# A change to a kernel

A Trainium2 kernel in raw Bass. Each change is traced through the code before it is run; then its result is given, and at the end why.

## The inputs

From the reference program:

~~~python
D_MODEL = 2048
BATCH = 1
SEQ = 256
DEPTH = 2
CHUNK = 64
N_META = 16
N_MIXERS = 2
N_S5_LAYERS = (DEPTH + 1) // 2
N_ATT_LAYERS = DEPTH // 2
EPS = 1e-6
S5_WIDTH = D_MODEL // 2
S5_GROUP = 16
S5_GROUPS = S5_WIDTH // S5_GROUP
S5_STATE = 64
DT_MIN = 1e-3
DT_MAX = 1e-1
HEAD_DIM = 64
N_HEADS = D_MODEL // HEAD_DIM
N_KV = N_HEADS // 8
GQA = N_HEADS // N_KV
Q_WIDTH = N_HEADS * HEAD_DIM
KV_WIDTH = N_KV * HEAD_DIM
WINDOW = 128
WINDOW_CHUNKS = WINDOW // CHUNK
REL_BUCKETS = 32
REL_MAX_DIST = 128
D_FF = 4 * D_MODEL
kernel_name = "hybrid_s5_swa_sink_streaming_trunk"
~~~

The reference program's inputs, by name, type and shape:

~~~text
x: float32 [1, 256, 2048]
meta_tokens: float32 [16, 2048]
norm_mix_gain: float32 [2, 2048]
norm_mlp_gain: float32 [2, 2048]
s5_w_in: float32 [1, 2048, 1024]
s5_log_dt: float32 [1, 64]
s5_a_re: float32 [1, 64, 64]
s5_a_im: float32 [1, 64, 64]
s5_b_re: float32 [1, 64, 64, 16]
s5_b_im: float32 [1, 64, 64, 16]
s5_c_re: float32 [1, 64, 16, 64]
s5_c_im: float32 [1, 64, 16, 64]
s5_d: float32 [1, 1024]
s5_w_glu: float32 [1, 1024, 1024]
s5_b_glu: float32 [1, 1024]
s5_w_out: float32 [1, 1024, 2048]
attn_w_qkv: float32 [1, 2048, 2560]
attn_q_gain: float32 [1, 64]
attn_k_gain: float32 [1, 64]
attn_sinks: float32 [1, 32]
attn_w_o: float32 [1, 2048, 2048]
rel_bias_table: float32 [32, 32]
mlp_w1: float32 [2, 2048, 8192]
mlp_w2: float32 [2, 8192, 2048]
~~~

## The kernel

This version passes the check below. Parts that the changes do not touch are left out, as marked.

~~~python
import math
from contextlib import ExitStack
import numpy as np
import concourse.bass as bass
from concourse import mybir
F32, F32R, I32 = mybir.dt.float32, mybir.dt.float32r, mybir.dt.int32
ACT, ALU, AX = mybir.ActivationFunctionType, mybir.AluOpType, mybir.AxisListType
D, NMETA, SEQ = 2048, 16, 256
L = NMETA + SEQ
KT = D // 128
EPS = 1e-6
WIDTH, GROUPS, GCH, STATE = D // 2, 64, 16, 64
CT = WIDTH // 128
PAIRS = GROUPS // 2
CHUNKS = L // 2
# ... lines 16 to 20 left out
H_IN, H_GLU, H_OUT, H_MLP0 = 0, 16, 24, 40
# ... lines 22 to 35 left out
V_GAIN, V_D, V_BGLU, V_QG, V_KG, NVEC = 0, 64, 72, 80, 81, 82
# ... lines 37 to 39 left out
def shape_constants():
# ... lines 41 to 52 left out
    far = np.log(np.maximum(n, 1).astype(np.float32) / np.float32(8)) / np.float32(math.log(16))
# ... lines 54 to 57 left out
def trunk(nc, x, meta, g_mix, g_mlp, w_in, log_dt, a_re, a_im, b_re, b_im, c_re, c_im, d_skip,
# ... lines 59 to 62 left out
    def sem(name):
        if name not in sems:
            sems[name] = ctx.enter_context(nc.semaphore(name))
        return sems[name]
    def sb(name, shape, dt=F32):
        return ctx.enter_context(nc.sbuf_tensor(name, shape, dt))
    def at(offset, name, shape, dt=F32):
        with ExitStack() as st:
# ... lines 71 to 76 stand in the diff
        h = sb("h", [128, KT, L])
        raw = sb("raw", [128, RING, 2, 512])
        whi = sb("whi", [128, RING, 2, 512], F32R)
        wlo = sb("wlo", [128, RING, 2, 512], F32R)
        cst = sb("cst", [128, 6, 128])
        vecs = sb("vecs", [128, NVEC])
        hbglu = sb("hbglu", [128, 8])
        sinkb = sb("sinkb", [128, NH])
        var = sb("var", [128, L])
        rs0 = sb("rs0", [128, L])
        rstd = sb("rstd", [128, L])
        acc = ctx.enter_context(nc.psum_tensor("acc", [128, 8, 512], F32))
        ident, ones, block64 = cst[:, 0, :], cst[:, 1, :], cst[:, 2, :]
        mask2, mask32 = cst[:, 3, :], cst[:, 4, :]
        steps, mask8 = cst[:, 5, 0:25], cst[:, 5, 32:40]
        HG, A0, AR = 0, 34816, 52224
        hg_hi = at(HG, "hg_hi", [128, KT, L], F32R)
        hg_lo = at(HG + 17408, "hg_lo", [128, KT, L], F32R)
        a_hi = at(A0, "a_hi", [128, CT, L], F32R)
        a_lo = at(A0 + 8704, "a_lo", [128, CT, L], F32R)
        rbuf = at(AR, "rbuf", [128, 4, L])
        asq = at(AR + 4352, "asq", [128, 4, L])
# ... lines 99 to 103 left out
        craw = at(AR + 17408, "craw", [128, 2, CT, 128])
# ... lines 105 to 110 left out
        wb = at(AR, "wb", [128, CT, 2, 2, 128])
        ca = at(AR + 17408, "ca", [128, 2, 2, CT, 128])
        bp = at(AR + 33792, "bp", [128, 2, 2, PAIRS * 32])
        cc = at(AR + 50176, "cc", [128, 2, CT, 128])
        cosb = at(AR + 58368, "cosb", [128, PAIRS, CHUNKS])
        sinb = at(A0, "sinb", [128, PAIRS, CHUNKS])
        kd = at(AR + 75776, "kd", [128, 2, CT, 128])
        bt = at(AR + 75776, "bt", [128, 2, GCH, PAIRS])
        btmp = at(AR + 75776 + 4096, "btmp", [128, 1024])
        bc = [at(A0 + 4096 * k, f"bc{k}", [128, 2, PAIRS, GCH]) for k in range(2)]
        prm = at(AR + 83968, "prm", [128, 24, PAIRS])
        angs = at(AR, "angs", [128, PAIRS, 25])
# ... lines 123 to 139 stand in the diff
        bias_m = at(AR + 34816, "bias_m", [128, 2, NH, NMETA])
        qn = at(AR + 38912, "qn", [128, 4, SEQ])
        kk = at(AR + 43008, "kk", [128, NKV, 2, KEYS - 128 + CHUNK + SEQ])
        pnw = at(AR + 53760, "pnw", [128, HEADS, 128])
        pnm = at(AR + 57856, "pnm", [128, HEADS, NMETA])
# ... lines 145 to 151 left out
        ksq = at(AR, "ksq", [128, 2, L])
        kv_ = at(AR + 2176, "kv_", [128, 2, L])
        ky = at(AR + 4352, "ky", [128, 2, L])
        vw = at(A0, "vw", [128, NC, NKV, HD])
        vm = at(A0 + 4096, "vm", [128, NKV, HEADS, HD])
        kvb = at(A0 + 12288, "kvb", [128, 4, L])
        o_hi = at(HG, "o_hi", [128, KT, SEQ], F32R)
        o_lo = at(HG + 17408, "o_lo", [128, KT, SEQ], F32R)
        hg3_hi = at(AR + 17408, "hg3_hi", [128, KT, L], F32R)
        hg3_lo = at(AR + 34816, "hg3_lo", [128, KT, L], F32R)
        gained = [(hg_hi, hg_lo)] * 3 + [(hg3_hi, hg3_lo)]
        out_rows = at(HG, "out_rows", [128, 2, D])
        bias_dram = nc.dram_tensor("bias_by_distance", (NH, NREL), F32, kind="Internal").ap()
        s_raw = [sem(f"raw_landed{k}") for k in range(RING)]
        block = ctx.enter_context(nc.Block())
        def half(h0, i):
            return h0 if i is None else h0 + 32 * i
        def load_half(sp, h0, i, src):
            if h0 >= RING:
                sp.wait_ge(sem("lo_split"), half(h0 - RING + 1, i))
            sp.dma_start(raw[:, h0 % RING, :, :], src).then_inc(s_raw[h0 % RING], 16)
        def split_hi(act, h0, i=None):
            k = h0 % RING
            n = 16 * (h0 // RING + 1)
            act.wait_ge(s_raw[k], n if i is None else n + 16 * (32 // RING) * i)
            if h0 >= RING:
                act.wait_ge(sem("half_used"), half(h0 - RING + 1, i))
            nc.scalar.activation(whi[:, k, :, :], raw[:, k, :, :], ACT.Copy).then_inc(sem("hi_split"), 1)
        def split_lo(dve, h0, i=None):
            k = h0 % RING
            dve.wait_ge(sem("hi_split"), half(h0 + 1, i))
            nc.vector.tensor_tensor(wlo[:, k, :, :], raw[:, k, :, :], whi[:, k, :, :],
                                    ALU.subtract).then_inc(sem("lo_split"), 1)
        def mm_half(pe, h0, i, bset, xh, xl, kt, cols, first, last, packed=False):
# ... lines 186 to 195 left out
            m.then_inc(sem("half_used"), 1)
        ALLT, REAL = slice(0, L), slice(NMETA, L)
        def mm_group(pe, h0, i, g0, gi, xh, xl, halves, cols, ready=None):
            if g0 >= 2:
                pe.wait_ge(sem("group_out"), g0 - 1 if gi is None else g0 - 1 + 6 * gi)
# ... lines 201 to 204 left out
        def norm_act(act, k, g, cols, written):
            act.wait_ge(*written)
            for t in range(4 * g, 4 * g + 4):
                last = nc.scalar.activation(gained[k][0][:, t, cols], h[:, t, cols], ACT.Copy,
                                            scale=vecs[:, V_GAIN + 16 * k + t:V_GAIN + 16 * k + t + 1])
# ... lines 210 to 212 left out
            nc.scalar.activation(sqb[:, :, cols], h[:, 4 * g:4 * g + 4, cols],
                                 ACT.Square).then_inc(sem("sq_ready"), 1)
# ... lines 215 to 234 left out
        def link(ins):
            chain[0] += 1
            ins.then_inc(sem("dve_chain"), 1)
            nc.vector.wait_ge(sem("dve_chain"), chain[0])
# ... lines 239 to 251 left out
        def norm_rstd_act(act, k, cols):
# ... lines 253 to 255 left out
            nc.scalar.activation(rs0[:, cols], rs0[:, cols], ACT.Exp, scale=-0.5).then_inc(sem("rs0_ready"), 1)
        STAT_BANK = [7, 4 * ((G_MLP0 + 1) % 2), 4 * ((G_QKV + 1) % 2), 4 * ((G_MLP1 + 1) % 2)]
        def mlp_pe(pe, H, G, layer, c, cols):
# ... lines 259 to 261 left out
            for g in range(2):
                def ready(j):
                    if c == 0 and g == 0 and j % 2 == 0:
                        pe.wait_ge(sem("hg_ready"), 4 * k + j // 2 + 1)
                    if c == 0 and g == 0 and j == 6:
                        pe.wait_ge(sem("group_out"), g0)
# ... lines 268 to 276 left out
        def mlp1_pe(pe, c):
            h0, g0 = H_MLP1 + 32 * c, G_MLP1 + 6 * c
            for g in range(2):
                def ready(j):
                    if c == 0 and g == 0 and j % 2 == 0:
                        pe.wait_ge(sem("hg_ready"), 12 + j // 2 + 1)
                    if c == 0 and g == 0 and j == 6:
                        pe.wait_ge(sem("group_out"), g0)
# ... lines 285 to 288 left out
            for g in range(4):
                bank = 4 * ((g0 + 2 + g) % 2)
                pe.wait_ge(sem("group_out"), g0 + 1 + g)
# ... lines 292 to 297 left out
                for j in range(4):
# ... lines 299 to 302 left out
                    for t in range(2):
                        for tb in range(2):
                            rows = slice(128 * tb, 128 * tb + 128)
# ... lines 306 to 309 left out
                    m.then_inc(sem("half_used"), 1)
# ... lines 311 to 325 left out
                    dve.wait_ge(sem("half_used"), half(h0 + j + 1, i))
# ... lines 327 to 333 left out
                            op0=ALU.max, op1=ALU.mult).then_inc(sem("group_out"), 1)
                    else:
                        g = ends - 2
                        dve.wait_ge(sem("group_out"), g0 + ends - 5 if i is None else g0 + ends - 5 + 6 * i)
# ... lines 338 to 343 left out
                            nc.vector.tensor_copy(dst, src).then_inc(sem("group_out"), 1)
                        else:
                            nc.vector.tensor_tensor(dst, dst, src, ALU.add).then_inc(sem("group_out"), 1)
# ... lines 347 to 352 left out
        def mlp_act(act, H, G, layer, c, i, cols, last_chunk):
            h0, g0 = (H + 32 * c, G + 6 * c) if i is None else (H, G)
            n = cols.stop - cols.start
            for j in range(32):
# ... lines 357 to 361 left out
                if ends in (0, 1):
                    cnt = 16 * layer + ends + (2 * c if i is None else 2 * i)
                    act.wait_ge(sem("group_out"), g0 + ends + 1 if i is None else g0 + ends + 1 + 6 * i)
                    if layer or c or ends or i is not None:
                        act.wait_ge(sem("a_ready"), cnt)
                    nc.scalar.activation(asq[:, :, 0:n], rbuf[:, :, 0:n], ACT.Square).then_inc(sem("a_sq_ready"), 1)
                    act.wait_ge(sem("a_sq_ready"), cnt + 1)
                    nc.scalar.activation(a_hi[:, 4 * ends:4 * ends + 4, 0:n], asq[:, :, 0:n],
                                         ACT.Copy).then_inc(sem("a_hi_ready"), 1)
                if last_chunk and ends is not None and ends >= 2 and layer == 0:
                    norm_act(act, 2, ends - 2, ALLT, (sem("group_out"), g0 + ends + 1))
# ... lines 373 to 378 left out
        def scale_c(eng, tt, lnk, power, re, im, done):
# ... lines 380 to 391 left out
            tt(o, o, t, ALU.subtract).then_inc(done, 1)
        @block.sync
        def _(sp):
            for tb in range(2):
                sp.dma_start(xs[:, tb, :], x[0, 128 * tb:128 * tb + 128, :]).then_inc(sem("x_landed"), 16)
# ... lines 397 to 423 left out
            for g in range(4):
                sp.wait_ge(sem("group_out"), G_MLP1 + 44 + g + 1)
# ... lines 426 to 429 left out
        def _(pe):
# ... lines 431 to 433 left out
            for b in range(4):
                if b == 1:
                    pe.wait_ge(sem("vec_landed"), 16 * 10)
                    tr(acc[:, 6, 0:NVEC], vrow[:, :], ident[0:NVEC, 0:NVEC]).then_inc(sem("start_tr"), 1)
# ... lines 438 to 462 left out
            def c_tr(q, bank):
                for t in range(4):
                    m = tr(acc[:, bank, 128 * t:128 * t + 128], craw[:, q // 2, 4 * (q % 2) + t, :], ident)
# ... lines 466 to 476 left out
            mm_group(pe, H_IN, None, G_IN, None, hg_hi, hg_lo, 8, ALLT, ready_in0)
            pe.wait_ge(sem("par_out"), 7)
            pe.wait_ge(sem("var_ready"), 1)
            mm_group(pe, H_IN + 8, None, G_IN + 1, None, hg_hi, hg_lo, 8, ALLT)
            pe.wait_ge(sem("bp_ready"), 2)
            for k in range(4):
                if k % 2 == 0:
                    pe.wait_ge(sem("group_out"), k // 2 + 1)
                for i in range(CT):
                    m = tr(acc[:, 2 * k + i // 4, 128 * (i % 4):128 * (i % 4) + 128],
# ... lines 487 to 501 stand in the diff
                    pe.wait_ge(sem("v_read"), i)
# ... lines 503 to 510 stand in the diff
            def s5_out(i):
                bank = 4 + i % 2
                if i == 0:
                    pe.wait_ge(sem("kd_ready"), 1)
                if i >= 2:
                    pe.wait_ge(sem("y_read"), i - 1)
                for r, power, s in ((0, 0, 0), (1, 1, 0), (1, 0, 1)):
                    nc.tensor.matmul(acc[:, bank, CHUNKS * r:CHUNKS * (r + 1)], kd[:, power, i, :],
# ... lines 519 to 550 stand in the diff
                def ready(j):
                    if g == 0 and j % 2 == 0:
                        pe.wait_ge(sem("z_ready"), j // 2 + 1)
                mm_group(pe, H_OUT + 4 * g, None, G_OUT + g, None, a_hi, a_lo, 4, ALLT, ready)
            for c in range(8):
                mlp_pe(pe, H_MLP0, G_MLP0, 0, c, ALLT)
            def kv_stats():
                pe.wait_ge(sem("group_out"), G_QKV + 1)
                pe.wait_ge(sem("ksq_ready"), 1)
                pe.wait_ge(sem("v_spread"), 1)
                for t in range(2):
                    nc.tensor.matmul(acc[:, 4 + t, 0:L], block64, ksq[:, t, :], start=True, stop=True)
                    for c in range(NC):
                        tr(acc[:, 6 + t, 128 * c:128 * c + 128],
                           vpad[:, t, NMETA + CHUNK * c:NMETA + CHUNK * c + 128], ident)
                    m = tr(acc[:, 4 + t, 384:512], vmd[:, t, :, :].rearrange("p a b -> p (a b)"), ident)
# ... lines 567 to 594 left out
            def turn_probs(s):
# ... lines 596 to 603 left out
                tr(acc[:, 6, 128:256], pnm[:, :, :].rearrange("p a b -> p (a b)"),
                   ident).then_inc(sem("t_ready"), 1)
            def values(s):
# ... lines 607 to 610 left out
                for par in range(2):
                    rows = slice(64 * par, 64 * par + 64)
# ... lines 613 to 635 left out
            for g in range(5):
# ... lines 637 to 640 left out
                if g >= 1:
                    pe.wait_ge(sem("group_out"), G_QKV + g)
                if g == 2:
                    pe.wait_ge(sem("kv_read"), 1)
                def ready(j):
                    if g == 0 and j % 2 == 0:
                        pe.wait_ge(sem("hg_ready"), 8 + j // 2 + 1)
                    if g == 0 and j == 6:
                        pe.wait_ge(sem("group_out"), G_QKV)
# ... lines 650 to 661 left out
            for k, (g, j) in enumerate(WO_ORDER):
                if j == 0:
                    if g == 0:
                        pe.wait_ge(sem("group_out"), G_WO)
                    if g == 1:
                        pe.wait_ge(sem("s_read"), 8)
                    if g == 2:
                        pe.wait_ge(sem("group_out"), G_WO + 1)
# ... lines 670 to 677 left out
        def _(act):
            act.dma_start(cst[:, :, :], consts.rearrange("p (a b) -> p a b", a=6)).then_inc(sem("cst_landed"), 16)
            rows = [(16 * k, (g_mix, g_mlp)[k % 2][k // 2].rearrange("(a b) -> a b", b=128)) for k in range(4)]
# ... lines 681 to 692 left out
            for part, b in enumerate((b_re, b_im)):
                act.dma_start(braw[:, part, :], b[0].rearrange("(q g) p c -> q (g p c)", g=2)).then_inc(sem("b_landed"), 16)
            for part, c in enumerate((c_re, c_im)):
                for dup in range(2):
                    act.dma_start(craw[:, part, :, 64 * dup:64 * dup + 64],
                                  c[0].rearrange("(i g) c p -> (g c) i p", i=CT)).then_inc(sem("c_landed"), 16)
            act.dma_start(sinkb[:, :], bass.AP(sinks.tensor, sinks.offset, [[0, 128], [1, NH]])).then_inc(sem("sink_landed"), 16)
# ... lines 700 to 705 left out
            def turns(src, dst_half, dst_full, ready, done):
                act.wait_ge(sem(ready), 1)
                nc.scalar.activation(dst_full, src, ACT.Sin, scale=SIN_FULL)
                nc.scalar.activation(dst_half, src, ACT.Sin, scale=SIN_FULL / 2).then_inc(sem(done), 1)
            def spread_b(power):
                act.wait_ge(sem("bc_ready"), 2 * power + 2)
                for part in range(2):
                    for g in range(2):
                        ps = slice(64 * g, 64 * g + 64)
                        op = nc.scalar.activation(
                            bp[ps, power, part, :].rearrange("p (q g c) -> p q g c", g=2, c=GCH)[:, :, g, :],
                            bc[power][ps, part, :, :], ACT.Copy)
                op.then_inc(sem("bp_ready"), 1)
            for j in range(12):
                split_hi(act, j + RING)
                if j == 5:
                    norm_rstd_act(act, 0, ALLT)
                if j == 9:
                    spread_b(0)
                if j == 11:
# ... lines 726 to 741 stand in the diff
                nc.scalar.activation(sinb[:, q, :], cosb[:, q, :], ACT.Sin, scale=SIN_FULL)
                nc.scalar.activation(cosb[:, q, :], cosb[:, q, :], ACT.Sin, scale=SIN_FULL / 2).then_inc(sem("angle_sines"), 1)
# ... lines 744 to 770 stand in the diff
                    g = j // 4
                    act.wait_ge(sem("half_used"), H_GLU + j + 1)
                    if g:
                        act.wait_ge(sem("z_ready"), g)
                    for n in range(4):
                        last = nc.scalar.activation(rbuf[:, n, :], acc[:, 4 * ((G_GLU + g) % 2) + n, 0:L], ACT.Tanh,
                                                    scale=0.5, bias=hbglu[:, 4 * g + n:4 * g + n + 1])
                    last.then_inc(sem("glu_tanh"), 1)
                    act.wait_ge(sem("group_out"), G_GLU + g + 1)
                    nc.scalar.activation(a_hi[:, 4 * g:4 * g + 4, :], rbuf[:, :, :], ACT.Copy,
                                         scale=0.5).then_inc(sem("z_hi_ready"), 1)
            for j in range(16):
                split_hi(act, H_OUT + j + RING)
                if j % 4 == 3:
                    norm_act(act, 1, j // 4, ALLT, (sem("group_out"), G_OUT + j // 4 + 1))
            act.wait_ge(sem("bias_stored"), 16)
            bd = bias_dram
            for par in range(2):
                act.dma_start(bias_w[64 * par:64 * par + 64, :, :],
                              bass.AP(bd.tensor, REL0 - 2 * CHUNK + 1, [[1, 64], [NREL, NH], [1, 128]])).then_inc(sem("bias_landed"), 16)
            for pr in range(2):
                for par in range(2):
                    first = REL0 - NMETA - CHUNK * (2 * pr + par + 1) + 1
                    act.dma_start(bias_m[64 * par:64 * par + 64, pr, :, :],
                                  bass.AP(bd.tensor, first, [[1, 64], [NREL, NH], [1, NMETA]])).then_inc(sem("bias_landed"), 16)
# ... lines 796 to 799 left out
            def inverse_root(v, y, ready, n, done):
# ... lines 801 to 803 left out
                nc.scalar.activation(y, y, ACT.Exp, scale=-0.5).then_inc(sem(done), 1)
            def q_squares(n):
                act.wait_ge(sem("group_out"), G_QKV + 2 + n)
                nc.scalar.activation(qsq[:, :, :], qn[:, :, :], ACT.Square).then_inc(sem("qsq_ready"), 1)
# ... lines 808 to 818 left out
            def turned(s):
# ... lines 820 to 822 left out
                nc.scalar.activation(ptm[:, :].rearrange("p (c q) -> p c q", q=CHUNK)[:, :, ::-1],
                                     acc[:, 6, 128:256].rearrange("p (c q) -> p c q", q=CHUNK),
                                     ACT.Copy).then_inc(sem("pt_ready"), 1)
            def out_rows(s):
                n, pr = s // 2, s % 2
                act.wait_ge(sem("o_made"), s + 1)
                nc.scalar.activation(o_sb[:, 4 * n:4 * n + 4, 128 * pr:128 * pr + 128],
                                     acc[:, 7, :].rearrange("p (t q) -> p t q", t=4), ACT.Copy).then_inc(sem("o_out"), 1)
            def out_hi(n):
                act.wait_ge(sem("o_out"), 2 * n + 2)
                if n == 0:
                    act.wait_ge(sem("half_used"), H_WO)
                nc.scalar.activation(o_hi[:, 4 * n:4 * n + 4, :], o_sb[:, 4 * n:4 * n + 4, :],
                                     ACT.Copy).then_inc(sem("o_hi_ready"), 1)
# ... lines 837 to 847 left out
            for j in range(40):
# ... lines 849 to 856 left out
                if j == 7:
                    act.wait_ge(sem("group_out"), G_QKV + 1)
                    nc.scalar.activation(ksq[:, :, :], kvb[:, 0:2, :], ACT.Square).then_inc(sem("ksq_ready"), 1)
# ... lines 860 to 868 left out
            for j in range(32):
# ... lines 870 to 875 left out
                if j in WO_ENDS:
                    norm_act(act, 3, WO_ENDS[j], REAL, (sem("group_out"), G_WO + WO_ENDS[j] + 1))
# ... lines 878 to 882 left out
        def _(pool):
            pchain = [0]
            def plink(ins):
                pchain[0] += 1
                ins.then_inc(sem("pool_chain"), 1)
                pool.wait_ge(sem("pool_chain"), pchain[0])
            tt = nc.gpsimd.tensor_tensor
            for g in range(4):
                pool.wait_ge(sem("sq_ready"), g + 1)
                plink(tt(sqb[:, 0:2, :], sqb[:, 0:2, :], sqb[:, 2:4, :], ALU.add))
                tt(ssq[:, g, :], sqb[:, 0, :], sqb[:, 1, :], ALU.add).then_inc(sem("ssq_ready"), 1)
            pool.wait_ge(sem("par_out"), 3)
            plink(nc.gpsimd.memset(bp[:, :, :, :], 0.0))
            pool.wait_ge(sem("factor_ready"), 1)
            pool.wait_ge(sem("bias_stored"), 16)
            for power in range(2):
                src = [bt[:, k, :, :].rearrange("p c q -> p q c") for k in range(2)] if power == 0 \
                    else [bc[0][:, k, :, :] for k in range(2)]
                f = [view(P(k), [[1, PAIRS], [0, GCH]]) for k in ((FRE, FIM), (BRE, BIM))[power]]
                t = btmp[:, 0:512].rearrange("p (q c) -> p q c", c=GCH)
                for part in range(2):
                    o = bc[power][:, part, :, :]
                    tt(o, f[0], src[part], ALU.mult)
                    plink(tt(t, f[1], src[1 - part], ALU.mult))
                    tt(o, o, t, ALU.subtract if part == 0 else ALU.add).then_inc(sem("bc_ready"), 1)
                    pool.wait_ge(sem("bc_ready"), 2 * power + part + 1)
            pool.wait_ge(sem("par_out"), 7)
            pool.wait_ge(sem("stat_ready"), 1)
            scale_c(pool, tt, plink, 0, BRE, BIM, sem("ca1_ready"))
# ... lines 912 to 934 stand in the diff
            pool.wait_ge(sem("kk_half"), 1)
            for n in range(NKV):
                p = n % 2
                pool.dma_start(kk[64 * (1 - p):64 * (1 - p) + 64, n, 1 - p, :],
                               kk[64 * p:64 * p + 64, n, p, :]).then_inc(sem("kk_landed"), 16)
            for s in range(8):
# ... lines 941 to 945 left out
                tt(pnw[:, 4:8, :], e_sb[s % 2][:, 4:8, 0:128], view(rd[:, 4:8], [[1, 4], [0, 128]]), ALU.mult)
                tt(pnm[:, :, :], e_sb[s % 2][:, :, 128:KEYS], view(rd, [[1, HEADS], [0, NMETA]]),
                   ALU.mult).then_inc(sem("p_ready"), 1)
        @block.vector
        def _(dve):
            v = nc.vector
            tt, ts, stt = v.tensor_tensor, v.tensor_scalar, v.scalar_tensor_tensor
            def x_out(b):
                dve.wait_ge(sem("x_tr"), b + 1)
                v.tensor_copy(h[:, 4 * b:4 * b + 4, :], acc[:, 4 * (b % 2):4 * (b % 2) + 4, 0:L]).then_inc(sem("x_out"), 1)
            x_out(0)
            dve.wait_ge(sem("start_tr"), 1)
            v.tensor_copy(vecs[:, :], acc[:, 6, 0:NVEC]).then_inc(sem("start_out"), 1)
# ... lines 959 to 962 left out
            v.tensor_copy(prow[:, 2, :].rearrange("q (g p) -> q g p", g=2),
                          view(dtrow[:, :], [[1, 2], [0, STATE]])).then_inc(sem("dt_spread"), 1)
# ... lines 965 to 1006 left out
            def params_1():
# ... lines 1008 to 1012 left out
                tt(P(F1), P(F1), P(T0), ALU.subtract).then_inc(sem("turn_ready"), 1)
# ... lines 1014 to 1033 left out
            def params_3():
# ... lines 1035 to 1039 left out
                tt(P(MAGT), P(MAG), P(MAG), ALU.mult).then_inc(sem("square_ready"), 1)
# ... lines 1041 to 1052 left out
            def angles(k):
# ... lines 1054 to 1061 left out
                else:
                    tt(flat, flat, rnd[:, :], ALU.subtract).then_inc(sem("angle_ready"), 1)
# ... lines 1064 to 1085 left out
            dve.wait_ge(sem("half_used"), H_IN + 16)
            for g in range(2):
                tt(u[:, 4 * g:4 * g + 4, :], acc[:, 4 * g:4 * g + 4, 0:L], view(rstd[:, :], [[0, 4], [1, L]]),
                   ALU.mult).then_inc(sem("group_out"), 1)
            for k in range(4):
                dve.wait_ge(sem("wb_tr"), k + 1)
                v.tensor_copy(wb[:, :, k // 2, k % 2, :],
                              acc[:, 2 * k:2 * k + 2, :].rearrange("p b (t n) -> p (b t) n", t=4)).then_inc(sem("wb_ready"), 1)
            def cosines(k):
                dve.wait_ge(sem("half_sq"), k + 1)
                c = cosb[:, ANGLE_PART[k], :].rearrange("p q j -> p (q j)")
                ts(c, c, -2.0, 1.0, ALU.mult, ALU.add).then_inc(sem("angle_ready"), 1)
                dve.wait_ge(sem("angle_ready"), k + 2)
            cosines(0)
            def responses_out():
                dve.wait_ge(sem("kd_tr"), 1)
                dve.wait_ge(sem("ca2_ready"), 1)
                tt(kd[:, :, :, :].rearrange("p r i n -> p (r i) n"),
                   acc[:, 4:8, :].rearrange("p b (t n) -> p (b t) n", t=4),
# ... lines 1105 to 1166 stand in the diff
                    g = j // 4
                    if g:
                        dve.wait_ge(sem("z_ready"), 1)
                    dve.wait_ge(sem("g_ready"), CT)
                    link(tt(asq[:, :, :], g_hi[:, 4 * g:4 * g + 4, :], g_lo[:, 4 * g:4 * g + 4, :], ALU.add))
                    dve.wait_ge(sem("glu_tanh"), g + 1)
                    stt(out=rbuf[:, :, :], in0=rbuf[:, :, :], scalar=1.0, in1=asq[:, :, :],
                        op0=ALU.add, op1=ALU.mult).then_inc(sem("group_out"), 1)
                    dve.wait_ge(sem("z_hi_ready"), g + 1)
                    stt(out=a_lo[:, 4 * g:4 * g + 4, :], in0=rbuf[:, :, :], scalar=0.5,
                        in1=a_hi[:, 4 * g:4 * g + 4, :], op0=ALU.mult, op1=ALU.subtract).then_inc(sem("z_ready"), 1)
            def residual(G, g, cols):
                n = cols.stop - cols.start
                dst = h[:, 4 * g:4 * g + 4, cols]
                tt(dst, dst, acc[:, 4 * ((G + g) % 2):4 * ((G + g) % 2) + 4, 0:n], ALU.add).then_inc(sem("group_out"), 1)
            for j in range(16):
                if j % 4 == 3:
                    dve.wait_ge(sem("half_used"), H_OUT + j + 1)
# ... lines 1185 to 1202 left out
            def softmax_max(s):
# ... lines 1204 to 1211 left out
                tt(p[:, :, 128:KEYS], acc[:, 6, 0:128].rearrange("p (h k) -> p h k", k=NMETA),
                   view(root, [[1, HEADS], [0, NMETA]]), ALU.mult).then_inc(sem("s_read"), 1)
# ... lines 1214 to 1233 left out
            def out_low(n):
                dve.wait_ge(sem("o_hi_ready"), n + 1)
                rows = (slice(None), slice(4 * n, 4 * n + 4))
                tt(o_lo[rows], o_sb[rows], o_hi[rows], ALU.subtract).then_inc(sem("o_ready"), 1)
# ... lines 1238 to 1249 left out
            for j in range(40):
# ... lines 1251 to 1253 left out
                if j % 8 == 7:
                    dve.wait_ge(sem("half_used"), H_QKV + j + 1)
                    b = 4 * ((G_QKV + g) % 2)
                    if g == 0:
                        tt(kvb[:, :, :], acc[:, b:b + 4, 0:L], view(rstd[:, :], [[0, 4], [1, L]]),
                           ALU.mult).then_inc(sem("group_out"), 1)
                        dve.wait_ge(sem("group_out"), G_QKV + 1)
# ... lines 1261 to 1265 left out
                    else:
                        if g > 1:
                            dve.wait_ge(sem("s_ready"), 2 * g - 2)
                        tt(qn[:, :, :].rearrange("p t (c q) -> p (t c) q", q=CHUNK)[:, :, ::-1],
                           acc[:, 0:2, :].rearrange("p b (c q) -> p (b c) q", q=CHUNK),
                           view(rstd[:, REAL], [[0, 4], [1, SEQ]]), ALU.mult).then_inc(sem("group_out"), 1)
# ... lines 1272 to 1274 left out
                if j == 9:
                    dve.wait_ge(sem("kv_stat"), 1)
                    ts(kv_[:, :, :], acc[:, 4:6, 0:L], EPS, None, ALU.add).then_inc(sem("kv_mean"), 1)
# ... lines 1278 to 1299 left out
                    dve.wait_ge(sem("half_used"), H_WO + j + 1)
                    dst = h[:, 4 * g:4 * g + 4, REAL]
                    tt(dst, dst, acc[:, WO_BANK[g]:WO_BANK[g] + 2, :].rearrange("p b (t n) -> p (b t) n", t=2),
                       ALU.add).then_inc(sem("group_out"), 1)
# ... lines 1304 to 1331 left out
~~~

## The check

Each version is built for the chip and then run in the instruction-level simulator with its race detector on. The run must end, and the outputs must be finite and agree with the reference within bounds. A version can fail by a data race, a semaphore race, a deadlock, NaN or inf, wrong values, a read of memory that it has not written, or a refusal by the build. The simulator fills memory that was never written with NaN and refuses most reads of bytes that still belong to an earlier tile.

## Change 1, to the kernel above

~~~diff
--- before.py
+++ after.py
@@ -71,6 +71,14 @@
             if offset:
                 st.enter_context(nc.sbuf_tensor(f"below_{name}", [128, offset // 4], F32))
             return st.enter_context(nc.sbuf_tensor(name, shape, dt))
+    BY_CHUNK = [[1, 2], [2, CHUNKS]]
+    BOTH = [[0, 2], [1, 4 * CHUNKS]]
+    def twice(table, i):
+        return view(table[:, 4 * i:4 * i + 4, :], BOTH)
+    def by_pair(t):
+        if not isinstance(t, bass.AP):
+            t = t[:, :, :]
+        return t.rearrange("p k (a c) -> p k a c", a=4)
     def view(ap, dims):
         return bass.AP(ap.tensor, ap.offset, [list(ap.ap[0])] + [list(d) for d in dims])
     with ctx:
@@ -123,17 +131,17 @@
         angr = at(AR + 3200, "angr", [128, PAIRS, 25])
         rnd = at(A0, "rnd", [128, PAIRS * CHUNKS])
         u = at(HG, "u", [128, CT, L])
-        rot = at(HG + 8704, "rot", [128, 4, 2, CHUNKS])
-        z = [at(HG + 13056, "z0", [128, 4, 2, CHUNKS]), at(AR + 50176, "z1", [128, 4, 2, CHUNKS])]
-        bs = at(AR + 33792, "bs", [128, 4, 2, CHUNKS])
-        st = [at(AR + 33792 + 4352 * (k + 1), f"st{k}", [128, 4, 2, CHUNKS]) for k in range(2)]
-        yb = at(AR + 33792 + 13056, "yb", [128, 2, L])
-        tb = at(AR + 33792 + 15232, "tb", [128, L])
-        ghb = at(AR + 50176 + 4352, "ghb", [128, 2, L])
-        thb = at(AR + 50176 + 6528, "thb", [128, L])
+        rot = at(HG + 8704, "rot", [128, 2, 4 * CHUNKS])
+        z = [at(HG + 13056, "z0", [128, 2, 4 * CHUNKS]), at(AR + 53376, "z1", [128, 2, 4 * CHUNKS])]
+        zc = [at(AR + 33792 + 4352 * k, f"zc{k}", [128, 2, 4 * CHUNKS]) for k in range(2)]
+        zs = [at(AR + 42496, "zs0", [128, 2, 4 * CHUNKS]), at(AR + 49024, "zs1", [128, 2, 4 * CHUNKS])]
+        tb = at(AR + 46848, "tb", [128, 2, CHUNKS])
+        thb = at(AR + 47936, "thb", [128, 2, CHUNKS])
+        yb, ghb = acc[:, 0:2, 272:272 + CHUNKS], acc[:, 2:4, 272:272 + CHUNKS]
         g_hi = at(HG + 17408, "g_hi", [128, CT, L], F32R)
         g_lo = at(HG + 26112, "g_lo", [128, CT, L], F32R)
-        um = [at(HG + 17408 + 4352, "um0", [128, 4, L]), at(HG + 26112 + 4352, "um1", [128, 4, L])]
+        decay = [at(HG + 17408 + 4352 + 2176 * k, f"decay{k}", [128, 4 * CHUNKS]) for k in range(2)]
+        dg = at(HG + 26112 + 4352, "dg", [128, CT, 128])
         s_sb = [at(AR + 4608 * k, f"s_sb{k}", [128, HEADS, KEYS]) for k in range(2)]
         e_sb = [at(AR + 9216 + 4608 * k, f"e_sb{k}", [128, HEADS, KEYS]) for k in range(2)]
         bias_w = at(AR + 18432, "bias_w", [128, NH, 128])
@@ -487,15 +495,18 @@
                            bp[:, k // 2, k % 2, 128 * i:128 * i + 128], ident)
                 m.then_inc(sem("wb_tr"), 1)
             def responses():
+                pe.wait_ge(sem("dg_ready"), 1)
                 for power in range(2):
                     for i in range(CT):
+                        o = acc[:, 4 + 2 * power + i // 4, 128 * (i % 4):128 * (i % 4) + 128]
+                        if power == 0:
+                            nc.tensor.matmul(o, ident, dg[:, i, :], start=True, stop=False)
                         for part in range(2):
-                            m = nc.tensor.matmul(acc[:, 4 + 2 * power + i // 4, 128 * (i % 4):128 * (i % 4) + 128],
-                                                 bp[:, power, part, 128 * i:128 * i + 128], cc[:, part, i, :],
-                                                 start=part == 0, stop=part == 1)
+                            m = nc.tensor.matmul(o, bp[:, power, part, 128 * i:128 * i + 128], cc[:, part, i, :],
+                                                 start=power == 1 and part == 0, stop=part == 1)
                 m.then_inc(sem("kd_tr"), 1)
             def s5_in(i):
-                pe.wait_ge(sem("um_ready"), i + 1)
+                pe.wait_ge(sem("group_out"), i // 4 + 1)
                 if i == 0:
                     pe.wait_ge(sem("wb_ready"), 4)
                 else:
@@ -503,8 +514,9 @@
                 for part in range(2):
                     for r in range(2):
                         for a in range(4):
+                            rows = slice(32 * a, 32 * a + 32)
                             m = nc.tensor.matmul(acc[:, a, CHUNKS * part:CHUNKS * (part + 1)],
-                                                 wb[:, i, 1 - r, part, :], um[i % 2][:, a, r::2],
+                                                 wb[rows, i, 1 - r, part, :], u[rows, i, r::2],
                                                  start=part == 0 and r == 0, stop=r == 1,
                                                  skip_group_check=True)
                 m.then_inc(sem("v_ready"), 1)
@@ -519,32 +531,29 @@
                                      u[:, i, s::2], start=r == 0, stop=False, skip_group_check=True)
                 if i == 0:
                     pe.wait_ge(sem("ca2_ready"), 1)
-                pe.wait_ge(sem("x_ready"), i + 1)
+                pe.wait_ge(sem("zs_ready"), i + 1)
+                pe.wait_ge(sem("zc_ready"), i + 1)
                 for r in range(2):
-                    for part in range(2):
+                    for part, zz, k in ((0, zc, 0), (1, zc, 1), (1, zs, 0), (0, zs, 1)):
                         for a in range(4):
                             m = nc.tensor.matmul(
                                 acc[32 * a:32 * a + 32, bank, CHUNKS * r + 1:CHUNKS * (r + 1)],
-                                ca[:, r, part, i, 32 * a:32 * a + 32], st[i % 2][:, a, part, 0:CHUNKS - 1],
-                                start=False, stop=part == 1, skip_group_check=True)
+                                ca[:, r, part, i, 32 * a:32 * a + 32], zz[i % 2][:, k, CHUNKS * a:CHUNKS * (a + 1) - 1],
+                                start=False, stop=zz is zs and k == 1, skip_group_check=True)
                 m.then_inc(sem("y_ready"), 1)
             def glu_half(j):
                 pe.wait_ge(sem("g_ready"), 2 * j + 2)
                 mm_half(pe, H_GLU + j, None, G_GLU % 2, g_hi, g_lo, 2 * j, ALLT, j == 0, j == 3)
-            for step in range(CT + 2):
-                if step < CT:
-                    s5_in(step)
-                if step == 0:
-                    responses()
-                if step == CT:
-                    pe.wait_ge(sem("v_read"), CT)
-                    glu_half(0)
-                    glu_half(1)
-                if step == CT + 1:
-                    glu_half(2)
-                if step >= 2:
-                    s5_out(step - 2)
-            glu_half(3)
+            s5_in(0)
+            responses()
+            for i in range(CT - 1):
+                s5_in(i + 1)
+                s5_out(i)
+            pe.wait_ge(sem("v_read"), CT)
+            glu_half(0)
+            s5_out(CT - 1)
+            for j in range(1, 4):
+                glu_half(j)
             pe.wait_ge(sem("y_read"), CT)
             mm_group(pe, H_GLU + 4, None, G_GLU + 1, None, g_hi, g_lo, 4, ALLT)
             for g in range(4):
@@ -726,16 +735,17 @@
                     spread_b(1)
                 if j == 1:
                     turns(P(F1), P(SH), P(SN), "turn_ready", "turn_sines")
-            def mask_u(i):
+            def decays(i):
                 if i == 0:
                     act.wait_ge(sem("half_used"), H_IN + 16)
-                act.wait_ge(sem("group_out"), i // 4 + 1)
+                    act.wait_ge(sem("decay_zero"), 1)
+                    act.wait_ge(sem("square_ready"), 1)
                 if i >= 2:
-                    act.wait_ge(sem("v_ready"), i - 1)
+                    act.wait_ge(sem("scan_ready"), i - 1)
                 for a in range(4):
-                    op = nc.scalar.activation(um[i % 2][:, a, :], u[:, i, :], ACT.Copy,
-                                              scale=mask32[:, 32 * a:32 * a + 1])
-                op.then_inc(sem("um_ready"), 1)
+                    op = nc.scalar.activation(decay[i % 2][:, CHUNKS * a + 1:CHUNKS * (a + 1)], view(ones[:, 0:1], [[0, CHUNKS - 1]]), ACT.Copy,
+                                              scale=prm[:, MAGT, 4 * i + a:4 * i + a + 1])
+                op.then_inc(sem("decay_ready"), 1)
             def chunk_angles(k):
                 q = ANGLE_PART[k]
                 act.wait_ge(sem("angle_ready"), 1)
@@ -744,27 +754,22 @@
                 act.wait_ge(sem("angle_sines"), k + 1)
                 nc.scalar.activation(cosb[:, q, :], cosb[:, q, :], ACT.Square).then_inc(sem("half_sq"), 1)
             chunk_angles(0)
-            mask_u(0)
-            mask_u(1)
+            decays(0)
             chunk_angles(1)
-            mask_u(2)
+            decays(1)
             for j in range(12, 16):
                 split_hi(act, j + RING)
-            mask_u(3)
             for i in range(CT):
-                act.wait_ge(sem("y_read"), i + 1)
-                if i:
-                    act.wait_ge(sem("th_ready"), i)
-                nc.scalar.activation(tb[:, :], yb[:, i % 2, :], ACT.Square,
-                                     scale=math.sqrt(0.044715)).then_inc(sem("ysq_ready"), 1)
+                act.wait_ge(sem("y_ready"), i + 1)
+                y = acc[:, 4 + i % 2, 0:L].rearrange("p (r c) -> p r c", r=2)
+                nc.scalar.activation(tb[:, :, :], y, ACT.Square, scale=math.sqrt(0.044715)).then_inc(sem("ysq_ready"), 1)
+                nc.scalar.activation(yb, y, ACT.Copy).then_inc(sem("y_read"), 1)
                 act.wait_ge(sem("t_made"), i + 1)
-                if i:
-                    act.wait_ge(sem("gh_ready"), i)
-                nc.scalar.activation(thb[:, :], tb[:, :], ACT.Tanh, scale=math.sqrt(2 / math.pi)).then_inc(sem("th_ready"), 1)
-                if i + 4 < CT:
-                    mask_u(i + 4)
+                nc.scalar.activation(thb[:, :, :], tb[:, :, :], ACT.Tanh, scale=math.sqrt(2 / math.pi)).then_inc(sem("th_ready"), 1)
+                if i + 2 < CT:
+                    decays(i + 2)
                 act.wait_ge(sem("gh_ready"), i + 1)
-                nc.scalar.activation(g_hi[:, i, :], ghb[:, i % 2, :], ACT.Copy, scale=0.5).then_inc(sem("g_hi_ready"), 1)
+                nc.scalar.activation(view(g_hi[:, i, :], BY_CHUNK), ghb, ACT.Copy, scale=0.5).then_inc(sem("g_hi_ready"), 1)
             for j in range(8):
                 split_hi(act, H_GLU + j + RING)
                 if j % 4 == 3:
@@ -912,23 +917,18 @@
             pool.wait_ge(sem("ca1_ready"), 1)
             pool.wait_ge(sem("square_ready"), 1)
             scale_c(pool, tt, plink, 1, AR2, AI2, sem("ca2_ready"))
-            for i in range(CT):
-                pool.wait_ge(sem("scan_ready"), i + 1)
-                if i == 0:
-                    pool.wait_ge(sem("kd_tr"), 1)
-                    pool.wait_ge(sem("angle_ready"), 2)
+            pool.wait_ge(sem("half_used"), H_IN + 16)
+            for k in range(2):
+                op = nc.gpsimd.memset(decay[k][:, 0::CHUNKS], 0.0)
+            op.then_inc(sem("decay_zero"), 1)
+            tt(dg[:, :, :], view(ident, [[0, CT], [1, 128]]), view(vecs[:, V_D:V_D + CT], [[1, CT], [0, 128]]),
+               ALU.mult).then_inc(sem("dg_ready"), 1)
+            for i in range(CT - 1):
+                pool.wait_ge(sem("zs_ready"), i + 1)
                 if i >= 2:
                     pool.wait_ge(sem("y_ready"), i - 1)
-                if i:
-                    pool.wait_ge(sem("x_ready"), i)
-                if i == 2:
-                    pool.wait_ge(sem("angle_ready"), 3)
-                s, zz = st[i % 2], z[i % 2]
-                rotation = [[CHUNKS, 4], [0, 2], [1, CHUNKS]]
-                tt(s[:, :, :, :], zz[:, :, :, :], view(cosb[:, 4 * i:4 * i + 4, :], rotation), ALU.mult)
-                plink(tt(bs[:, :, :, :], zz[:, :, :, :], view(sinb[:, 4 * i:4 * i + 4, :], rotation), ALU.mult))
-                tt(s[:, :, 0, :], s[:, :, 0, :], bs[:, :, 1, :], ALU.subtract)
-                tt(s[:, :, 1, :], s[:, :, 1, :], bs[:, :, 0, :], ALU.add).then_inc(sem("x_ready"), 1)
+                tt(zc[i % 2][:, :, :], z[i % 2][:, :, :], twice(cosb, i),
+                   ALU.mult).then_inc(sem("zc_ready"), 1)
             pool.wait_ge(sem("g_ready"), CT)
             nc.gpsimd.memset(kk[:, :, :, :], 0.0)
             nc.gpsimd.memset(vpad[:, :, :], 0.0).then_inc(sem("kv_zero"), 1)
@@ -1105,62 +1105,68 @@
                    view(mask32, [[0, 16], [1, 128]]), ALU.mult).then_inc(sem("kd_ready"), 1)
             def rotate_in(i):
                 zz = z[i % 2]
-                bcast = [[CHUNKS, 4], [0, 2], [1, CHUNKS]]
-                vin = view(acc[:, 0:4, 0:2 * CHUNKS], [[512, 4], [CHUNKS, 2], [1, CHUNKS]])
+                vin = view(acc[:, 0:4, 0:2 * CHUNKS], [[CHUNKS, 2], [512, 4], [1, CHUNKS]])
                 dve.wait_ge(sem("v_ready"), i + 1)
                 if i:
                     dve.wait_ge(sem("scan_ready"), i)
-                tt(rot[:, :, :, :], vin, view(cosb[:, 4 * i:4 * i + 4, :], bcast), ALU.mult)
+                tt(by_pair(rot), vin, by_pair(twice(cosb, i)), ALU.mult)
                 if i >= 2:
-                    dve.wait_ge(sem("x_ready"), i - 1)
-                tt(zz[:, :, :, :], vin, view(sinb[:, 4 * i:4 * i + 4, :], bcast), ALU.mult).then_inc(sem("v_read"), 1)
+                    dve.wait_ge(sem("zc_ready"), i - 1)
+                    dve.wait_ge(sem("zs_ready"), i - 1)
+                tt(by_pair(zz), vin, by_pair(twice(sinb, i)), ALU.mult).then_inc(sem("v_read"), 1)
+            def scan(i):
+                zz = z[i % 2]
                 dve.wait_ge(sem("v_read"), i + 1)
-                tt(rot[:, :, 0, :], rot[:, :, 0, :], zz[:, :, 1, :], ALU.add)
-                link(tt(rot[:, :, 1, :], rot[:, :, 1, :], zz[:, :, 0, :], ALU.subtract))
-                for a in range(4):
-                    for part in range(2):
-                        op = v.tensor_tensor_scan(
-                            out=zz[:, a, part, :], data0=view(prm[:, MAGT, 4 * i + a:4 * i + a + 1], [[0, CHUNKS]]),
-                            data1=rot[:, a, part, :], initial=0.0, op0=ALU.mult, op1=ALU.add)
+                tt(rot[:, 0, :], rot[:, 0, :], zz[:, 1, :], ALU.add)
+                link(tt(rot[:, 1, :], rot[:, 1, :], zz[:, 0, :], ALU.subtract))
+                dve.wait_ge(sem("decay_ready"), i + 1)
+                for part in range(2):
+                    op = v.tensor_tensor_scan(out=zz[:, part, :], data0=decay[i % 2][:, :], data1=rot[:, part, :],
+                                              initial=0.0, op0=ALU.mult, op1=ALU.add)
                 op.then_inc(sem("scan_ready"), 1)
-            def s5_y(i):
-                dve.wait_ge(sem("y_ready"), i + 1)
-                by_chunk = [[1, 2], [2, CHUNKS]]
-                stt(out=view(yb[:, i % 2, :], by_chunk), in0=view(u[:, i, :], by_chunk),
-                    scalar=vecs[:, V_D + i:V_D + i + 1],
-                    in1=view(acc[:, 4 + i % 2, 0:L], [[CHUNKS, 2], [1, CHUNKS]]),
-                    op0=ALU.mult, op1=ALU.add).then_inc(sem("y_read"), 1)
+            def rotate_out(i):
+                zz, o = z[i % 2], zs[i % 2]
+                sine = sinb[:, 4 * i:4 * i + 4, :].rearrange("p a c -> p (a c)")
+                dve.wait_ge(sem("scan_ready"), i + 1)
+                if i >= 2:
+                    dve.wait_ge(sem("y_ready"), i - 1)
+                tt(o[:, 0, :], zz[:, 0, :], sine, ALU.mult)
+                stt(out=o[:, 1, :], in0=zz[:, 1, :], scalar=-1.0, in1=sine, op0=ALU.mult,
+                    op1=ALU.mult).then_inc(sem("zs_ready"), 1)
+                if i == CT - 1:
+                    tt(zc[i % 2][:, :, :], zz[:, :, :], twice(cosb, i),
+                       ALU.mult).then_inc(sem("zc_ready"), 1)
             def s5_cubic(i):
                 dve.wait_ge(sem("ysq_ready"), i + 1)
-                stt(out=tb[:, :], in0=tb[:, :], scalar=1.0, in1=yb[:, i % 2, :],
-                    op0=ALU.add, op1=ALU.mult).then_inc(sem("t_made"), 1)
+                dve.wait_ge(sem("y_read"), i + 1)
+                stt(out=tb[:, :, :], in0=tb[:, :, :], scalar=1.0, in1=yb, op0=ALU.add,
+                    op1=ALU.mult).then_inc(sem("t_made"), 1)
             def s5_gelu(i):
                 dve.wait_ge(sem("th_ready"), i + 1)
-                if i >= 2:
-                    dve.wait_ge(sem("g_hi_ready"), i - 1)
-                stt(out=ghb[:, i % 2, :], in0=thb[:, :], scalar=1.0, in1=yb[:, i % 2, :],
-                    op0=ALU.add, op1=ALU.mult).then_inc(sem("gh_ready"), 1)
+                stt(out=ghb, in0=thb[:, :, :], scalar=1.0, in1=yb, op0=ALU.add, op1=ALU.mult).then_inc(sem("gh_ready"), 1)
             def s5_low(i):
                 dve.wait_ge(sem("g_hi_ready"), i + 1)
-                stt(out=g_lo[:, i, :], in0=ghb[:, i % 2, :], scalar=0.5, in1=g_hi[:, i, :],
+                stt(out=view(g_lo[:, i, :], BY_CHUNK), in0=ghb, scalar=0.5, in1=view(g_hi[:, i, :], BY_CHUNK),
                     op0=ALU.mult, op1=ALU.subtract).then_inc(sem("g_ready"), 1)
-            for s in range(CT + 3):
+            for s in range(CT + 2):
                 if s == 2:
                     cosines(1)
                 if s < CT:
                     rotate_in(s)
+                if s >= 2:
+                    s5_gelu(s - 2)
+                if s < CT:
+                    scan(s)
                 if s == 0:
                     responses_out()
+                if s < CT:
+                    rotate_out(s)
                 if 1 <= s <= 4:
                     split_lo(dve, 11 + s + RING)
-                if 3 <= s:
-                    s5_gelu(s - 3)
-                if 2 <= s <= CT + 1:
-                    s5_y(s - 2)
-                if 3 <= s:
-                    s5_low(s - 3)
-                if 2 <= s <= CT + 1:
-                    s5_cubic(s - 2)
+                if s >= 2:
+                    s5_low(s - 2)
+                if 1 <= s <= CT:
+                    s5_cubic(s - 1)
             for j in range(8):
                 split_lo(dve, H_GLU + j + RING)
                 if j % 4 == 3:
~~~

### Trace

1. Hunks in order.
   - Helpers `BY_CHUNK`, `twice`, `by_pair` are added.
   - The layout is redrawn: `rot`, `z`, `zc`, `zs`, `tb`, `thb` change shape, move or appear. `yb`/`ghb` become PSUM columns 272:408 of banks 0-1 and 2-3. `um` is replaced by `decay` and `dg`.
   - PE: `responses` adds an ident × `dg` term. `s5_in` uses 32-row tiles of `wb` and `u`. `s5_out` reads `zc` and `zs`. The step order changes.
   - ACT: `mask_u` becomes `decays`. The GELU stage reads `y` from PSUM.
   - Pool: it writes the `decay` zeros, `dg`, and `zc` for i = 0..6.
   - DVE: `rotate_in`, `scan` and `rotate_out` are split, `s5_y` is removed, and `s5_gelu(s - 2)` stands before `scan(s)`.

2. Bytes in the AR region. `4 * CHUNKS` is 544 floats, 2176 bytes, so a pair takes 4352.
   - `zc0` 33792..38144, `zc1` ..42496, `zs0` ..46848, `tb` ..47936, `thb` ..49024, `zs1` ..53376, `z1` ..57728. `cosb` starts at 58368, so these do not overlap one another.
   - They lie over `bp` (33792..50176) and `cc` (50176..58368). Could a write come before `responses` has read those? The first writer among them is `rotate_out(0)`, after `responses_out()`, which waits `kd_tr` 1 and `ca2_ready` 1. `z1` is first written in `rotate_in(1)`, later still. Pool's `zc0` waits `zs_ready` 1, which follows. The removed Pool wait on `kd_tr` is covered by that.

3. Bytes in the HG region.
   - `rot` 8704..13056 and `z0` 13056..17408 lie beyond `u` (8 × 1088 = 8704).
   - `decay0` is 21760..23936 and `decay1` 23936..26112. `dg` is 30464..34560, below 34816.
   - `g_hi` starts at 17408 with 1088 bytes per i: row 4 is 21760..22848, row 5 22848..23936, rows 6 and 7 23936..26112. Rows 4 and 5 are therefore exactly `decay0`, and rows 6 and 7 exactly `decay1`. Step 7 returns to this.
   - `dg` lies under `g_lo` rows 4..7. It is read in `responses`, and DVE has passed `kd_tr` long before `s5_low(4)`. No conflict there.

4. New PE operands.
   - `s5_in`: `wb[rows, ...]` and `u[rows, i, r::2]` both start at 0/32/64/96, one row tile per a, and row tile a writes bank a. Different row tiles never share a bank here. Column tiles and K = 32 are legal by the Trainium skill's TensorE page.
   - Part 0, r = 0 starts the bank; part 1 has start False on clear bits and overwrites. The sums are right, because only the 32 rows of the pair feed bank a, as the mask did.
   - `responses`: for power 0, ident × `dg` starts each 128-column block and the two `bp` products add. The block is complete before the next start clears the bits. `dg` puts D on the diagonal, later multiplied by mask32, whose visible use keeps 32-blocks; this replaces the removed `s5_y` term.

5. New DVE and ACT operands. `s5_cubic` and `s5_gelu` each have one PSUM tensor input (`yb`), and `s5_low` has one (`ghb`). `rotate_in` has one. Writes to PSUM are fp32. `dg` and `zc` on Pool touch SBUF only. `by_pair(twice(...))` is [2, 4, 136], equal to `vin`. Nothing printed gives the build cause to refuse.

6. Semaphores, for a deadlock.
   - s = 0: `scan(0)` needs `decay_ready` 1, which ACT gives after `decay_zero`; that needs only `H_IN + 16` halves. `responses` needs `dg_ready`, from Pool, which does not wait on PE's S5 stage.
   - s = 1: `s5_cubic(0)` needs `ysq_ready` 1, so `y_ready` 1; PE runs `s5_in(1)` (needs `v_read` 1, made) and then `s5_out(0)` (`zs_ready` 1, `zc_ready` 1).
   - s = 6: `s5_gelu(4)` needs `th_ready` 5, so `t_made` 5, made at s = 5. `scan(6)` needs `decay_ready` 7, from `decays(6)`, in ACT trip 4, needing `scan_ready` 5, made at s = 4.
   - s = 8: `s5_cubic(7)` needs `y_ready` 8; `s5_out(7)` follows `glu_half(0)`, which needs `g_ready` 2. No cycle is found.

7. Does the row-4 write of `g_hi` come after the last read of `decay0`?
   - ACT trip i = 4 issues `decays(6)`, which fills `decay[0]`. Next come `act.wait_ge(sem("gh_ready"), 5)` and the write of `view(g_hi[:, 4, :], BY_CHUNK)`, all 272 floats of 21760..22848.
   - DVE at s = 6 runs `rotate_in(6)`, then `s5_gelu(4)`, which raises `gh_ready` to 5, and only then `scan(6)`, whose two scans read `data0=decay[0][:, :]`, bytes 21760..23936.
   - The release for ACT's write thus comes before the scans. ACT does not wait `scan_ready` 7 here; its last wait on that semaphore was for 5. `scan(6)` waits `decay_ready` 7, which was raised before the `g_hi` write. So the write and the read are ordered in neither direction.
   - The first half of the decay row, pairs a = 0 and 1, would hold GELU values if ACT wins, which is also wrong data.

8. The neighbours of that write. `g_hi` row 5 needs `gh_ready` 6, from `s5_gelu(5)` at s = 7. That follows `scan(6)` in DVE order, and `rotate_out(6)` waited `scan_ready` 7 first. Rows 6 and 7 need gelu at s = 8 and 9, after `scan(7)`. Only row 4 is exposed, and no loop end rescues it.

9. PSUM banks for `yb` and `ghb`.
   - ACT trip 0 writes `yb` in banks 0-1 after `y_ready` 1. PE then moves to `s5_in(2)`, which waits `v_read` 2 and writes banks 0..3. Nothing orders ACT's write of `yb` with those matmuls.
   - DVE's `rotate_in(1)` reads banks 0..3. PE can finish `s5_out(0)` without any increment from it, so ACT's bank 0-1 write is unordered with that read too.
   - The columns are disjoint (0:272 against 272:408). Does that help? The Trainium skill's PSUM page states that two engines on one bank and quadrant at once collide even at disjoint columns. This is a bank conflict in every trip where they overlap.

10. Data kept in `yb` is otherwise handed over properly: ACT trip i+1 rewrites it after `gh_ready` i+1, and `ghb` is rewritten after `s5_low(i)` has seen `g_hi_ready`. PE's start flag clears bits, not data.

11. Weighing. Two unordered pairs are found. The bank sharing of step 9 comes first in time, from trip 0. The `g_hi` row 4 write against the read of `decay0` in `scan(6)` shares the very bytes and is unordered on every schedule. Both are data races; wrong values would only be their consequence. The forecast is that the race detector stops the version.

Verdict before the run: it fails with a data race (chance of passing: 4 in 100).

### Result

The version failed with a data race.

~~~text
PsumBankConflict: PSUM bank conflict (core 0): Activation WRITE(acc) and the earlier PE WRITE(acc) both use PSUM bank 0, partitions 0-31, and nothing orders them: the earlier instruction is PE instruction #637 and engine Activation is only synchronized with PE instructions through #628.
Prior Instruction I-1528 :  PE Matmult out=[dt.float32@acc_set+136:[[4096, 128], [1, 136]]] in=[dt.float32@u_set+544:[[2176, 32], [2, 136]], dt.float32@wb_set+1408:[[4096, 32], [1, 128]]] start_tensor_calc=False stop_tensor_calc=False tile_size=(32, 128) tile_position=(0, 0) 
Current Instruction I-16302 : ACT Activation out=[dt.float32@acc_set+272:[[4096, 128], [512, 2], [1, 136]]] in=[dt.float32@acc_set+2048:[[4096, 128], [1, 272]], 0, 1, 0] func=ActivationFunctionType.Copy  update:S[y_read]++1
~~~

## Trying a fix

Step 9 found this: #637 belongs to `s5_in` on PE, I-16302 is ACT's `yb` copy, ordered only through #628. Banks 6 and 7 are free after `responses_out`. Step 7's `decay0` race needs `scan_ready` 7; DVE's last `zc_ready` increment can also overtake Pool's seventh.

~~~diff
--- before.py
+++ after.py
@@ -138,5 +138,5 @@
         tb = at(AR + 46848, "tb", [128, 2, CHUNKS])
         thb = at(AR + 47936, "thb", [128, 2, CHUNKS])
-        yb, ghb = acc[:, 0:2, 272:272 + CHUNKS], acc[:, 2:4, 272:272 + CHUNKS]
+        yb, ghb = [acc[:, b, 0:L].rearrange("p (r c) -> p r c", r=2) for b in (6, 7)]
         g_hi = at(HG + 17408, "g_hi", [128, CT, L], F32R)
         g_lo = at(HG + 26112, "g_lo", [128, CT, L], F32R)
@@ -770,4 +770,6 @@
                     decays(i + 2)
                 act.wait_ge(sem("gh_ready"), i + 1)
+                if i == 4:
+                    act.wait_ge(sem("scan_ready"), 7)
                 nc.scalar.activation(view(g_hi[:, i, :], BY_CHUNK), ghb, ACT.Copy, scale=0.5).then_inc(sem("g_hi_ready"), 1)
             for j in range(8):
@@ -1135,4 +1137,5 @@
                     op1=ALU.mult).then_inc(sem("zs_ready"), 1)
                 if i == CT - 1:
+                    dve.wait_ge(sem("zc_ready"), CT - 1)
                     tt(zc[i % 2][:, :, :], zz[:, :, :], twice(cosb, i),
                        ALU.mult).then_inc(sem("zc_ready"), 1)
~~~

`kd_ready` and `y_ready` order the first `yb` write after the old use of banks 6 and 7, and `glu_half(3)` waits `g_ready` 8 before `G_GLU + 1` takes them. `scan(6)` needs only `decay_ready` 7, raised before the new ACT wait, and Pool's seventh product needs only `zs_ready` 7 and `y_ready` 5, so neither wait closes a cycle. The risk is a left-out user of those banks or another hidden fault; passing is likely. Chance of passing: 82 in 100.

The patched version passed the check.

The pass confirms that the three edits together satisfy the detector; no run tested one alone, and the patched version was not run on a chip. They cure the faults. That banks 6 and 7 stay free rests partly on left-out lines. "`scan(6)` needs only `decay_ready` 7" is incomplete: `scan(6)` also waits `v_read` 7, which `rotate_in(6)` raises after `v_ready` 7. That closes no cycle, because DVE passes the wait for `v_ready` 7 before `s5_gelu(4)` lets ACT reach its new wait. Given up are the spare columns, ACT's freedom to write row 4 before `scan(6)`, and DVE's freedom to form its last `zc` product before Pool's seventh.

## Why change 1 failed

The PSUM page's rule decides: two engines on one bank and quadrant need an order, even at disjoint columns. In the starting kernel `yb` and `ghb` were SBUF buffers, which kept the writes to them off the banks of `s5_in`. A chip would be harmed wherever the two writes overlap in time: the page reports error 1004 for overlapping TensorE and ScalarE writes at disjoint columns (measured on one host), with the ScalarE write mostly dropped.

The trace in hindsight. The forecast was right, and step 9 decided it. Step 7's race is real by the code, though no run reported it; in the patched version ACT waits `scan_ready` 7 before it writes row 4.

At least two faults were missed. Step 9 did not follow `ghb` in banks 2 and 3, which DVE writes beside `s5_in`. Step 6 looked only for deadlock, and its statement that `decay_zero` needs only the `H_IN + 16` halves is incomplete: Pool also waits `ca1_ready` and `square_ready`, among others, before it. Those waits closed no cycle in the run that passed. The fault it missed is another: DVE's last `zc_ready` increment, possible once the count is 6, could meet PE's wait for 7 before Pool wrote `zc` for i = 6. The patched version moves `ghb` to bank 7 and makes DVE wait for Pool's seventh increment before it adds its own, so that increment is ordered after those that PE's wait counts.

To carry over. When a change moves a scratch buffer into spare columns of PSUM, check every other engine that uses the same bank and quadrant, whatever the columns, for an order between the two. Where a second engine begins to increment a semaphore, check whether its increment can meet a wait meant for the first.
